# A change to a kernel

A Trainium2 kernel in raw Bass. Each change is traced through the code before it is run; then its result is given, and at the end why.

## The inputs

From the reference program:

~~~python
D_MODEL = 1024
BATCH = 1
SEQ = 256
DEPTH = 2
CTX_LEN = 256
GRID_W = 64
N_BRANCH = 4
BRANCH_W = D_MODEL // 2
RET_HEADS = 4
RET_DH = BRANCH_W // RET_HEADS
RET_CHUNK = 128
SC_KERNEL = 3
CF_KERNEL = 31
ATT_HEADS = 8
ATT_KV_HEADS = 2
ATT_DH = BRANCH_W // ATT_HEADS
ATT_KV_W = ATT_KV_HEADS * ATT_DH
ATT_BLOCK = 128
WINDOW = 128
ROPE_BASE = 10000.0
ROPE_AXIS_FREQS = ATT_DH // 4
EPS = 1e-6
NEG_INF = -1e30
IN_NAMES = ('ret_q', 'ret_k', 'ret_v', 'ret_z',
            'sc_b', 'sc_c', 'sc_x', 'sc_z',
            'cf_glu', 'cf_z',
            'att_q', 'att_k', 'att_v', 'att_z',
            'merge_gates')
IN_SIZES = (BRANCH_W, BRANCH_W, BRANCH_W, BRANCH_W,
            BRANCH_W, BRANCH_W, BRANCH_W, BRANCH_W,
            2 * BRANCH_W, BRANCH_W,
            BRANCH_W, ATT_KV_W, ATT_KV_W, BRANCH_W,
            N_BRANCH * D_MODEL)
IN_TOTAL = sum(IN_SIZES)
N_MIXERS = 2
N_A = (DEPTH + 1) // 2
N_B = DEPTH // 2
D_RNN = D_MODEL
RG_BLOCKS = 4
def setup_inputs(seed=0):
    out = dict(first_inputs(seed))
    for name, value in second_inputs(seed + 1).items():
        if name != "x":
            out[name + "_2"] = value
    return out
def setup_inputs(seed=0):
    import zlib
    import numpy as np
    out = dict(_drawn_inputs(seed))
    spreads = {}
    factors = {'cf_conv_b': 6.894,
     'cf_ln_b': 8.0,
     'att_sink': 8.0,
     'ffn_conv_b_2': 7.082,
     'rg_conv_b_2': 4.303,
     'rg_ba_2': 48.635,
     'rg_bx_2': 22.341,
     'gla_b_alpha_2': 8.0}
    for name, (base, spread) in spreads.items():
        noise = np.random.default_rng([zlib.crc32(name.encode()), seed]).standard_normal(out[name].shape)
        drawn = base * np.exp(spread * noise) if base else spread * noise
        out[name] = jnp.asarray(drawn.astype(out[name].dtype))
    for name, factor in factors.items():
        out[name] = (out[name] * factor).astype(out[name].dtype)
    return out
~~~

## The kernel

This version passes the check below. Parts that the changes do not touch are left out, as marked.

~~~python
from contextlib import ExitStack
import numpy as np
import concourse.bass as bass
from concourse import mybir
F32 = mybir.dt.float32
F32R = mybir.dt.float32r
ACT = mybir.ActivationFunctionType
ALU = mybir.AluOpType
AX_X = mybir.AxisListType.X
P = 128
D = 1024
KT = D // P
S = 256
ST = S // P
BW = 512
BT = BW // P
# ... lines 17 to 20 left out
SC_K, CF_K, FF_K, RG_K = 3, 31, 3, 4
# ... lines 22 to 35 left out
LATE_N = S + 2
# ... lines 37 to 40 left out
MERGE_ORDER = ("sc", "ret", "att", "cf")
PARAMS = dict(norm_w=2 * 8, gn_w=2 * 4, sc_w=2 * 4 * SC_K, cf_w=2 * 4 * CF_K, cf_b=2 * 4, ln_w=2 * 4, ln_b=2 * 4,
# ... lines 43 to 47 left out
START = 4
# ... lines 49 to 52 left out
    at, out = 0, {}
# ... lines 54 to 57 left out
PARAM_AT, N_PARAM = offsets(PARAMS)
TABLE_AT, N_TABLE = offsets(TABLES)
# ... lines 60 to 62 left out
    def does(self, *names):
        self.n += 1
        for name in names:
            assert name not in self.now, name
            self.now[name] = self.n
        return self.sem, 1
    def did(self, name):
        if name in self.now:
            return self.sem, self.now[name]
        return self.sem, (self.known[name] if self.known is not None else 1)
def program(nc, io, counts):
    ctx = ExitStack()
    with ctx:
        def sbuf(name, cols, dtype=F32):
            return ctx.enter_context(nc.sbuf_tensor(name, [P, cols], dtype))
# ... lines 78 to 81 left out
        vector = Steps(sem("vector_done"), counts["vector"])
        scalar = Steps(sem("scalar_done"), counts["scalar"])
        def emptied(name):
# ... lines 85 to 95 left out
        params_landed, early_landed, tables_landed = sem("params_landed"), sem("early_landed"), sem("tables_landed")
        start_landed = [sem(f"start_landed{i}") for i in range(2 * START)]
        c_rows_landed, c2_landed, shapes_landed = sem("c_rows_landed"), sem("c2_landed"), sem("shapes_landed")
        x_landed, late_landed, out_landed = sem("x_landed"), sem("late_landed"), sem("out_landed")
# ... lines 100 to 108 stand in the diff
            at, n = PARAM_AT[name]
            ap = params[:, at:at + n]
# ... lines 111 to 117 left out
        def table(name):
            at, n = TABLE_AT[name]
            return tables[:, at:at + n]
# ... lines 121 to 126 left out
        at = TABLE_AT["ahead"][0]
# ... lines 128 to 148 left out
        s_br = carve(2288, BT, 2 * S)
        f_br = carve(4336, BT, 2 * S)
# ... lines 151 to 153 left out
        z_sil = dict(ret=carve(8432, BT, 2 * S), att=carve(10480, BT, 2 * S), cf=carve(12528, BT, 2 * S))
        merged = carve(8432, KT, 2 * S)
        att_k, att_ks = carve(14576, 2 * S), carve(15088, 2 * S)
        att_v = carve(15600, 2 * ST, P)
        state = carve(16112, HEADS, 2, P)
        branch = dict(ret=ret_o, sc=s_br, cf=f_br, att=att_o)
        def merged_part(l, lo, k):
            if l:
                return (h_lo if lo else h_hi)[:, k, S:2 * S]
            if k < 6:
                at = (0, 2288, 6384)[k // 2] + 4 * S * (k % 2) + 2 * S * lo
                return arena_r[:, at:at + 2 * S]
            return (h_lo if lo else h_hi)[:, k, 0:2 * S]
# ... lines 167 to 172 stand in the diff
        def row_of(i):
            return arena[:, 17408 + 2 * P * i:17408 + 2 * P * i + 2 * P]
        start_scratch = carve(16384, D)
# ... lines 176 to 194 left out
        act_t = work[0:4]
# ... lines 196 to 200 left out
        small = sbuf("small", 256)
# ... lines 202 to 204 left out
        soft_p = small[:, 56:80]
        k_decay = small[:, 80:112].rearrange("p (l d t h) -> p l d t h", l=2, d=2, t=2)
        nsink = small[:, 112:128].rearrange("p (l h) -> p l h", l=2)
        lp = [small[:, 128 + 24 * i:152 + 24 * i] for i in range(4)]
        log_g = small[:, 224:240].rearrange("p (l d h) -> p l d h", l=2, d=2)
        lam8, lam8n = small[:, 240:248], small[:, 248:256]
        warm = sbuf("warm", 16)
        mods = sbuf("mods", 2 * 48 + 2 * 16 + 2 * 48 + 2 * 32 + 24 + 28)
        mod1 = [mods[:, 48 * l:48 * l + 48].rearrange("p (n v) -> p n v", v=2) for l in range(2)]
        gain1 = [mods[:, 96 + 16 * l:112 + 16 * l].rearrange("p (n v) -> p n v", v=2) for l in range(2)]
        mod2 = [mods[:, 128 + 48 * l:176 + 48 * l] for l in range(2)]
        gain2 = [mods[:, 224 + 32 * l:256 + 32 * l].rearrange("p (q t) -> p q t", q=4) for l in range(2)]
# ... lines 217 to 227 left out
        def bank(name):
            return psum[bank_at[name] % BANKS]
# ... lines 230 to 240 left out
        def section(l, name, i, run):
            tiles = (f"att_k {l}", f"att_v {l}") if name == "att_kv" else [f"{name} {l}.{2 * i + j}" for j in range(2)]
            split_cols(f"w {name} {l}.{i}", tiles, io["w_in"][l], IN_COL[name] + 256 * i, run)
        def split_until(tile):
            i = unit_of[tile]
            u = i
            for v in range(i + 1, min(i + AHEAD + 1, len(w_units))):
                if w_units[v][2] != "rg late" or w_units[i][2] == "rg late":
                    u = v
            return u
        pairs = KT // 2 * len(MERGE_ORDER)
        mods = [("mod", 0, c) for c in range(16, 24)] + [("mod", 1, c) for c in range(24)]
# ... lines 253 to 275 left out
        for l in range(2):
            run = f"in {l}"
# ... lines 278 to 280 left out
            for i in range(2):
                section(l, "cf_g", i, run)
                section(l, "cf_a", i, run)
            for a in ("ret_q", "ret_k", "ret_v", "att_q"):
# ... lines 285 to 293 stand in the diff
                    section(l, a, i, run)
# ... lines 295 to 334 left out
        ffn_slabs(1)
# ... lines 336 to 341 stand in the diff
            return carve(SLAB * i, 2, D)
        slab_of = {name: n for n, (name, _, _) in enumerate(stream)}
# ... lines 344 to 350 left out
        def _(pe):
# ... lines 352 to 356 left out
            def open_bank(name):
# ... lines 358 to 360 left out
                if n >= BANKS:
                    pe.wait_ge(*emptied(order[n - BANKS]))
# ... lines 363 to 365 left out
            def keep_clock(n):
                b = state_["bank"]
                if b >= BANKS:
                    pe.wait_ge(*emptied(order[b - BANKS]))
                for _ in range(n):
                    pe.matmul(psum[b % BANKS][:, 0:S], ones, tables[:, 0:S], start=True, stop=True)
            def tile(name, w, c0, rhs, n, free=None):
                out = open_bank(name)
                nk = w.shape[1]
                for k in range(nk):
                    m = pe.matmul(out[:, 0:n], w[:, k, c0:c0 + P], rhs(k), start=k == 0, stop=k == nk - 1)
                m.then_inc(*tensor.does("filled " + name, *([f"used {free}"] if free else [])))
# ... lines 378 to 393 left out
            def project(name, n, hi=part(h_hi, 0), lo=part(h_lo, 0), ready=None, tiles=KT):
                w = unit(name)
                out = open_bank(name)
                for k in range(tiles):
                    if ready:
                        ready(k)
                    m = three_products(out[:, 0:n], w, k, hi(k, n), lo(k, n), k == 0, k == tiles - 1)
                m.then_inc(*tensor.does("filled " + name, w[2]))
# ... lines 402 to 412 left out
            def turn_tokens(name, src, tiles):
                pe.wait_ge(*scalar.did("rows " + name))
                out = open_bank("turned " + name)
                for t in range(tiles):
                    m = pe.transpose(out[:, P * t:P * t + P], src[:, P * t:P * t + P], ident)
                m.then_inc(*tensor.does("filled turned " + name))
            def shift_rows(i):
                pe.wait_ge(start_landed[i], 16)
                w = start_slot(i)
                out = open_bank(f"shift row {i}")
                for k in range(KT):
                    m = pe.matmul(out[0:2, 0:256], csil[:, k, 0:2], w[:, k, :], start=k == 0, stop=k == KT - 1)
                m.then_inc(*tensor.does(f"filled shift row {i}"))
            def shift_cols(i):
                pe.wait_ge(*scalar.did(f"shift row {i}"))
                out = open_bank(f"shift {i}")
                for j in range(2):
                    m = pe.transpose(out[:, 2 * j:2 * j + 2], row_of(i)[0:2, P * j:P * j + P], ident[0:2, 0:2])
                m.then_inc(*tensor.does(f"filled shift {i}"))
# ... lines 432 to 450 left out
            for l in range(2):
                nx = 2 * S if l == 0 else S
                groups = (0, 1) if l == 0 else (0,)
                if l == 0:
                    pe.wait_ge(early_landed, 16)
                    shift_rows(0)
# ... lines 457 to 470 stand in the diff
                    pe.wait_ge(tables_landed, 16)
                    for name in todo[GROUP:]:
                        project(name, nx)
                else:
# ... lines 475 to 478 left out
                    pe.wait_ge(*scalar.did("shift hi n1 1"))
                    pe.wait_ge(*vector.did("shift lo n1 1"))
# ... lines 481 to 493 left out
                for n in range(BT):
                    project(f"att_q {l}.{n}", nx)
                    if n == 0:
# ... lines 497 to 508 stand in the diff
                        pe.wait_ge(*scalar.did(f"ret_k {l}.{hd}"))
# ... lines 510 to 518 left out
                for hd in range(HEADS):
                    out = open_bank(f"state {l}.{hd}")
                    for d in range(2):
                        pe.wait_ge(*vector.did(f"k_wt {l}.{ST - 1}.{d}"))
# ... lines 523 to 535 left out
                def ret_out(hd, g):
# ... lines 537 to 548 left out
                                          start=False, stop=d == 1)
# ... lines 550 to 556 stand in the diff
                ret_out(*units[-1])
                att = [(g, t, q) for g in groups for t in range(BT) for q in range(ST)]
                def att_scores(i):
                    g, t, q = att[i]
                    keys = 0 if g == 0 else S
                    for s in range(2):
# ... lines 563 to 565 left out
                        out = open_bank(name)
# ... lines 567 to 576 stand in the diff
                        name = f"at {l}.{i}.{s}"
# ... lines 578 to 596 left out
                pe.wait_ge(*scalar.did(f"att_v {l}"))
                att_scores(0)
# ... lines 599 to 610 stand in the diff
                    pe.wait_ge(*scalar.did(f"ret_o {l}.{hd}.{groups[-1]}"))
# ... lines 612 to 862 left out
        def _(act):
            def evacuate(name, dst, func=ACT.Copy, also=(), last=True, **kw):
                act.wait_ge(*tensor.did("filled " + name))
                names = list(also) + ([f"emptied {name}"] if last else [])
                src = bank(name)[0:dst.shape[0], 0:int(np.prod(dst.shape[1:]))]
                if len(dst.shape) == 3:
                    src = src.rearrange("p (a b) -> p a b", a=dst.shape[1])
                return nc.scalar.activation(dst, src, func, **kw)\
                    .then_inc(*scalar.does(*names))
# ... lines 872 to 883 left out
            def first_units(tile):
                split_to(unit_of[tile] + PARTS - 1)
# ... lines 886 to 901 left out
            def projected(name, dst, func=ACT.Copy, also=(), **kw):
                split_to(split_until(name))
                return evacuate(name, dst, func, also, **kw)
# ... lines 905 to 921 left out
            def shift_row(i):
                evacuate(f"shift row {i}", row_of(i)[0:2, :], also=[f"shift row {i}"])
            def shift_col(i):
                name = f"shift {i}"
                act.wait_ge(*tensor.did("filled " + name))
                for j in range(2):
                    a = nc.scalar.activation(mod1[0][:, 2 * i + j, :], bank(name)[:, 2 * j:2 * j + 2], ACT.Identity,
                                             bias=param("b_mod", 2)[:, 0, 2 * i + j:2 * i + j + 1])
                a.then_inc(*scalar.does("emptied " + name, f"shift col {i}"))
            def modulated(name, groups, shift, before=None):
                for k in range(KT):
                    if before:
                        before(k)
                    act.wait_ge(*vector.did(f"normed {name}.{k}"))
                    for g in groups:
                        a = nc.scalar.activation(h_hi[:, k, S * g:S * g + S], dve_t[k % 4][:, S * g:S * g + S],
# ... lines 938 to 948 stand in the diff
                    a = nc.scalar.activation(c_rows[:, v, :], c_rows[:, v, :], ACT.Silu)
                a.then_inc(*scalar.does(f"c rows {n}"))
# ... lines 951 to 983 stand in the diff
                        else ("u", 2, ACT.Sigmoid, ACT.Sigmoid)
                    if l == 0:
                        split_to(split_until(name))
# ... lines 987 to 992 left out
                def normed_high(part, g, k):
                    act.wait_ge(*vector.did(f"normed {part}.{k}"))
                    nc.scalar.activation(h_hi[:, k, S * g:S * g + S], normed_at(g, k), ACT.Identity,
                                         bias=mod1[1][:, k, g:g + 1]).then_inc(*scalar.does(f"hi {part}.{k}"))
# ... lines 997 to 1031 left out
                        turned_v(BT - 1)
                projected(f"att_k {l}", att_k, also=[f"att_k {l}"])
# ... lines 1034 to 1050 stand in the diff
                        for d in range(2):
                            a = nc.scalar.activation(act_t[hd % 2][:, S * d:S * d + S],
                                                     table("q_pos")[:, S * d:S * d + S], ACT.Exp,
                                                     scale=log_g[:, l, d, hd:hd + 1])
                        a.then_inc(*scalar.does(f"q_dec {l}.{hd}"))
                        act.wait_ge(*vector.did(f"expo {l}.{hd}"))
                        nc.scalar.activation(act_t[2 + hd % 2][:], stat2[:], ACT.Exp)\
                            .then_inc(*scalar.does(f"decay {l}.{hd}"))
# ... lines 1059 to 1061 left out
                att = [(g, t, q) for g in groups for t in range(BT) for q in range(ST)]
                def att_turned(i):
                    nb = 4 - 2 * att[i][0]
                    for s in range(2):
# ... lines 1066 to 1076 stand in the diff
                        n = 2 * S - S * g
                        o = 2 * (i % 2)
                        act.wait_ge(*vector.did(f"att_m {l}.{i}"))
                        for s in range(2):
# ... lines 1081 to 1083 left out
                            nc.scalar.activation(exps[o + s][:, 0:n], bank(name)[:, 0:n], ACT.Exp, scale=ATT_SCALE,
                                                 bias=soft_m[:, o + s:o + s + 1], accum_out=soft_s[:, o + s:o + s + 1])\
                                .then_inc(*scalar.does(f"att_e {l}.{i}.{s}", "emptied " + name))
# ... lines 1087 to 1095 stand in the diff
                    for n in ns:
                        projected(f"{a}_z {l}.{n}", z_sil[a][:, n, 0:nx], ACT.Silu, [f"{a}_z {l}.{n}"])
                def high_parts(b):
                    for t in range(BT):
# ... lines 1100 to 1107 stand in the diff
                        .then_inc(*scalar.does(f"sq gv {l}.{hd}"))
# ... lines 1109 to 1119 left out
                for a in ("ret", "att"):
                    for n in range(BT):
                        act.wait_ge(*scalar.did(f"{a}_z raw {l}.{n}"))
                        nc.scalar.activation(z_sil[a][:, n, 0:nx], z_sil[a][:, n, 0:nx], ACT.Silu)\
                            .then_inc(*scalar.does(f"{a}_z {l}.{n}"))
# ... lines 1125 to 1313 left out
            for n in range(KT):
# ... lines 1315 to 1317 left out
                nc.scalar.activation(sq8[:, n, :], bank(name)[:, 0:S], ACT.Square)\
                    .then_inc(*scalar.does(name, "emptied " + name))
# ... lines 1320 to 1326 left out
        def _(dve):
            def step(ins, *names):
                ins.then_inc(*vector.does(*names))
            def after(name):
                dve.wait_ge(*vector.did(name))
            def filled(name):
                dve.wait_ge(*tensor.did("filled " + name))
            def settled():
                dve.wait_ge(vector.sem, vector.n)
            def inverse(name, n):
                settled()
# ... lines 1338 to 1344 stand in the diff
                    for g in groups:
                        sl = slice(S * g, S * g + S)
                        ins = nc.vector.scalar_tensor_tensor(dve_t[k % 4][:, sl], xT[:, k, sl], gain(k, g),
                                                             stat2[:, sl], ALU.mult, ALU.mult)
                        step(ins, *([f"normed {name}.{k}"] if g == groups[-1] else []))
                def low(i):
                    dve.wait_ge(*scalar.did(f"hi {name}.{i}"))
                    after(f"normed {name}.{i}")
                    for g in groups:
                        sl = slice(S * g, S * g + S)
# ... lines 1355 to 1373 stand in the diff
                                                    ALU.mult, ALU.subtract), f"lo {name}.{k}")
            def shift_low(name, hi, lo, shift):
                dve.wait_ge(*scalar.did(f"shift hi {name}"))
                step(nc.vector.tensor_tensor(lo[:, :, 0:2], bcast(shift, 2), hi[:, :, 0:2].bitcast(F32), ALU.subtract),
                     f"shift lo {name}")
            def late_scale(name):
                filled(name)
                step(nc.vector.tensor_copy(late_bias(name), bank(name)[:, 0:1]))
                out = bank(name)[:, 2:LATE_N]
# ... lines 1383 to 1390 stand in the diff
                    u = fed["n"]
                    n, half, _ = w_units[u]
# ... lines 1393 to 1404 left out
            def split_for(tile):
                split_to(split_until(tile))
            def first_units(tile):
                split_to(unit_of[tile] + PARTS - 1)
            def bcast(ap, n):
# ... lines 1410 to 1449 stand in the diff
                if kind == "mod":
# ... lines 1451 to 1464 left out
            def start_blocks_done(i):
                dve.wait_ge(start_landed[i], 16)
                for j in range(2):
                    modulate_block("mod", 0, 2 * i + j, start_blocks(i)[:, j, :], start_scratch)
                vector.now[f"start mod {i}"] = vector.n
            def modulation1(l, a, b):
                step(nc.vector.scalar_tensor_tensor(gain1[l][:, a:b, :], mod1[l][:, 8 + a:8 + b, :], 1.0,
                                                    bcast(param("norm_w", 2)[:, l, a:b], 2), ALU.add, ALU.mult),
                     f"gain1 {l}.{a}")
                after(f"gain1 {l}.{a}")
            def modulation2(l):
                after(f"ada {l}.47")
                g = param("norm_g", 2, 4)
                for q in range(2):
                    c = 24 * q
                    step(nc.vector.scalar_tensor_tensor(gain2[l][:, 2 * q, :], mod2[l][:, c + 8:c + 16], 1.0,
# ... lines 1481 to 1506 stand in the diff
                dve.wait_ge(tables_landed, 16)
                def grouped(ap):
                    return ap.rearrange("p (g s) -> p g s", g=ng)
                def short_in(n, late):
# ... lines 1511 to 1516 left out
                    dve.wait_ge(*scalar.did(f"sc_c {l}.{n}"))
                    filled(name)
                    out = bank(name)
                    if late:
                        ins = nc.vector.scalar_tensor_tensor(cx[l][:, n, 0, 1:S + 1], out[:, 2:LATE_N], late_bias(name),
                                                             act_t[n % 2][:, 0:S], ALU.add, ALU.mult)
                    else:
                        ins = nc.vector.tensor_tensor(cx[l][:, n, 0:ng, 1:S + 1], grouped(out[:, 0:nx]),
# ... lines 1525 to 1613 left out
                for k in range(CF_K):
                    for n in range(BT):
# ... lines 1616 to 1623 left out
                        else:
                            after(f"cf {l}.{n}.{k - 1}")
# ... lines 1626 to 1641 stand in the diff
                    name = f"kT {l}.{t}"
# ... lines 1643 to 1664 left out
                for n, (hd, g) in enumerate(units):
                    if g == 0:
                        if hd:
                            dve.wait_ge(*scalar.did(f"decay {l}.{hd - 1}"))
# ... lines 1669 to 1677 left out
                        for d in range(2):
                            ins = nc.vector.tensor_tensor(dve_t[hd % 2][:, S * d:S * d + S], ret_q[:, hd, 0:S],
                                                          act_t[hd % 2][:, S * d:S * d + S], ALU.mult)
                            step(ins, *([f"q_wt {l}.{hd}"] if d else []))
                        dve.wait_ge(*scalar.did(f"decay {l}.{hd}"))
                    name = f"rs {l}.{hd}.{g}"
                    filled(name)
                    if n >= 2:
# ... lines 1686 to 1691 stand in the diff
                    g, t, q = att[i]
# ... lines 1693 to 1713 left out
                def att_weights(i):
# ... lines 1715 to 1725 left out
                    for s in range(2):
                        if i >= 2:
                            dve.wait_ge(*tensor.did(f"filled at {l}.{i - 2}.{s}"))
                        step(nc.vector.tensor_scalar(dve_t[2 * (i % 2) + s][:, 0:n], exps[o + s][:, 0:n],
                                                     soft_e[:, 4 + s:5 + s], None, ALU.mult), f"att_p {l}.{i}.{s}")
                def att_store(i):
                    g, t, q = att[i]
                    name = f"ao {l}.{i}"
                    filled(name)
# ... lines 1735 to 1754 stand in the diff
                    step(nc.vector.scalar_tensor_tensor(ret_o[:, hd, 0:nx], bank(name)[:, 0:nx], -1.0 / P,
                                                        ret_o[:, hd, 0:nx], ALU.mult, ALU.add),
# ... lines 1757 to 1759 left out
                for t in range(BT):
# ... lines 1761 to 1770 stand in the diff
                    for t in range(BT):
                        low_part(f"br {l}.{b}.{t}", branch_lo[b][:, t, 0:nx], branch[b][:, t, 0:nx],
# ... lines 1773 to 2073 left out
    return dict(tensor=tensor.now, vector=vector.now, scalar=scalar.now)
# ... lines 2075 to 2087 left out
    row, col = (i // 64).astype(np.float32), (i % 64).astype(np.float32)
# ... lines 2089 to 2143 left out
    _, counts = build(None)
# ... lines 2145 to 2148 left out
~~~

## The check

Each version is built for the chip and then run in the instruction-level simulator with its race detector on. The run must end, and the outputs must be finite and agree with the reference within bounds. A version can fail by a data race, a semaphore race, a deadlock, NaN or inf, wrong values, a read of memory that it has not written, or a refusal by the build. The simulator fills memory that was never written with NaN and refuses most reads of bytes that still belong to an earlier tile.

## Change 1, to the kernel above

~~~diff
--- before.py
+++ after.py
@@ -100,9 +100,9 @@
         ring = [sbuf(f"ring{i}", SLAB) for i in range(RING)]
         params, tables = sbuf("params", N_PARAM), sbuf("tables", N_TABLE)
         xT = sbuf("xT", KT * 2 * S)[:].rearrange("p (t s) -> p t s", t=KT)
-        h_parts = [sbuf(n, KT * (2 * S + 4), F32R)[:].rearrange("p (t s) -> p t s", t=KT) for n in ("h_hi", "h_lo")]
-        h_hi, h_lo = (h[:, :, 2:2 + 2 * S] for h in h_parts)
-        g_hi, g_lo = (h[:, :, 0:LATE_N] for h in h_parts)
+        h_parts = [sbuf(n, KT * (2 * S + 16), F32R)[:].rearrange("p (t s) -> p t s", t=KT) for n in ("h_hi", "h_lo")]
+        h_hi, h_lo = (h[:, :, 16:16 + 2 * S] for h in h_parts)
+        g_hi, g_lo = (h[:, :, 14:14 + LATE_N] for h in h_parts)
         w_hi, w_lo = ([sbuf(f"{n}{i}", KT * P, F32R)[:].rearrange("p (t n) -> p t n", t=KT) for i in range(PARTS)]
                       for n in ("w_hi", "w_lo"))
         def param(name, *dims):
@@ -167,6 +167,11 @@
         def parts_of(at):
             return arena_r[:, at:at + BT * 2 * S].rearrange("p (t s) -> p t s", t=BT)
         branch_hi = parts_of(16656)
+        z_sil["sc"] = carve(16656, BT, 2 * S)
+        def z_part(l, a, n):
+            if l == 0:
+                return z_sil[a][:, n, :]
+            return f_br[:, n, S:2 * S] if a == "sc" else z_sil[a][:, n, 0:S]
         branch_lo = dict(ret=parts_of(6384), sc=parts_of(2288), cf=parts_of(4336), att=parts_of(0))
         x1_hi, x1_lo = (arena_r[:, c:c + KT * LATE_N].rearrange("p (t s) -> p t s", t=KT)
                         for c in (8432, 8432 + KT * LATE_N))
@@ -285,9 +290,9 @@
                 for i in range(2):
                     section(l, a, i, run)
             section(l, "att_kv", 0, run)
-            for i in range(2):
-                section(l, "sc_b", i, run)
-                section(l, "sc_z", i, run)
+            for n in ("sc_b", "sc_z"):
+                for i in range(2):
+                    section(l, n, i, run)
             run = f"merge {l}"
             for a in ("ret_z", "att_z", "cf_z"):
                 for i in range(2):
@@ -336,6 +341,13 @@
         def first_tiles(l):
             return [f"{n} {l}.{2 * i + j}" for a, b in (("sc_c", "sc_x"), ("cf_g", "cf_a")) for i in range(2)
                     for n in (a, b) for j in range(2)]
+        def side_tiles(l):
+            names = [f"{n} {l}.{i}" for n in ("sc_b", "sc_z", "ret_z", "att_z") for i in range(BT)]
+            first, mid = (2, (1, 3)) if l == 0 else (2 * BT, ())
+            rest = names[first + len(mid):]
+            steps = (1 + (l == 0)) * 2 * BT + 1
+            in_step = [rest[len(rest) * i // steps:len(rest) * (i + 1) // steps] for i in range(steps)]
+            return names[:first], dict(zip(mid, names[first:])), in_step
         def start_slot(i):
             return carve(SLAB * i, KT, 256)
         def start_blocks(i):
@@ -457,14 +469,12 @@
                     sum_all("n1 0", 2 * S, KT)
                     shift_cols(0)
                     shift_rows(1)
-                    shift_rows(2)
                     shift_cols(1)
                 def later_shifts(k):
-                    if k == 2:
-                        shift_cols(2)
-                        shift_rows(3)
-                    if k == 4:
-                        shift_cols(3)
+                    if k in (2, 4):
+                        shift_rows(1 + k // 2)
+                    if k in (3, 5):
+                        shift_cols(1 + k // 2)
                 todo = first_tiles(l)
                 if l == 0:
                     project_group(todo[:GROUP], nx, both_parts("n1 0"), before=later_shifts)
@@ -497,12 +507,11 @@
                         turn_tokens(f"ret_v {l}.{BT - 1}", act_t[(BT - 1) % 2], 2 * ST)
                 project(f"att_k {l}", 2 * S)
                 project(f"att_v {l}", 2 * S)
-                for i in range(2):
-                    for n in ("sc_b", "sc_z"):
-                        for j in range(2):
-                            project(f"{n} {l}.{2 * i + j}", nx)
-                            if (n, i, j) == ("sc_b", 0, 0):
-                                turn_tokens(f"att_v {l}", act_t[0], 2 * ST)
+                first, in_ret, in_step = side_tiles(l)
+                for name in first:
+                    project(name, nx)
+                    if name == first[0]:
+                        turn_tokens(f"att_v {l}", act_t[0], 2 * ST)
                 for t in range(ST):
                     out = open_bank(f"kT {l}.{t}")
                     for hd in range(HEADS):
@@ -550,7 +559,9 @@
                     m.then_inc(*tensor.does("filled " + name))
                 for n, (hd, g) in enumerate(units):
                     ret_scores(hd, g)
-                    if n == 1:
+                    if n in in_ret:
+                        project(in_ret[n], nx)
+                    elif n == 1:
                         keep_clock(8)
                     if n:
                         ret_out(*units[n - 1])
@@ -567,10 +578,6 @@
                         pe.matmul(out[:, 0:2 * S - keys], att_q[rows, t, S * g + P * q:S * g + P * q + P],
                                   k_src[rows, keys:2 * S], start=True, stop=True)\
                             .then_inc(*tensor.does("filled " + name))
-                def gate_of(i):
-                    every = len(att) // (2 * BT)
-                    n = i // every
-                    return (("ret", "att")[n // BT], l, n % BT) if i % every == 0 and n < 2 * BT else None
                 def att_turn(i):
                     g, t, q = att[i]
                     for s in range(2):
@@ -599,12 +606,15 @@
                 for i in range(len(att) + 2):
                     if i + 1 < len(att):
                         att_scores(i + 1)
-                    if gate_of(i):
-                        project("%s_z %d.%d" % gate_of(i), nx)
+                    side = in_step[i] if i < len(in_step) else []
+                    for name in side[:1]:
+                        project(name, nx)
                     if i >= 2:
                         att_out(i - 2)
-                    if i == 1:
-                        keep_clock(5 if l == 0 else 11)
+                    for name in side[1:]:
+                        project(name, nx)
+                    if l and i == 1:
+                        keep_clock(11)
                     if 1 <= i <= len(att):
                         att_turn(i - 1)
                 for hd in range(HEADS):
@@ -938,11 +948,9 @@
                                                  ACT.Identity, bias=shift(k, g))
                     a.then_inc(*scalar.does(f"hi {name}.{k}"))
             def start_shift(k):
-                if k == 2:
-                    shift_col(2)
-                    shift_row(3)
-                if k == 4:
-                    shift_col(3)
+                if k in (4, 6):
+                    shift_row(k // 2)
+                    shift_col(k // 2)
             def silu_rows(n):
                 act.wait_ge(c_rows_landed, 16 * n)
                 for v in range(2):
@@ -951,33 +959,29 @@
             act.wait_ge(params_landed, 16)
             nc.scalar.activation(small[:, 32:56], param("c_vec"), ACT.Silu).then_inc(*scalar.does("csil"))
             silu_rows(1)
-            at = PARAM_AT["decay"][0]
-            both = params[:, at:at + 24]
-            nc.scalar.activation(lp[0], both, ACT.Abs).then_inc(*scalar.does("lp abs"))
-            act.wait_ge(*scalar.did("lp abs"))
-            nc.scalar.activation(lp[1], lp[0], ACT.Exp, scale=-1.0).then_inc(*scalar.does("lp exp"))
             for l in range(2):
                 nx = 2 * S if l == 0 else S
                 groups = (0, 1) if l == 0 else (0,)
                 if l == 0:
                     act.wait_ge(early_landed, 16)
-                    shift_row(0)
                     act.wait_ge(x_landed, 32)
-                    square_all("n1 0", 2 * S, KT, lambda k: xT[:, k, :])
+                    square_all("n1 0", 2 * S, KT, lambda k: xT[:, k, :], also=lambda k: k == 3 and shift_row(0))
                     deviation("n1 0", 2 * S, D)
                     shift_col(0)
                     shift_row(1)
-                    first_units("sc_c 0.0")
-                    shift_row(2)
+                    split_to(1)
                     shift_col(1)
+                    split_to(3)
                     modulated("n1 0", (0, 1), lambda k, g: mod1[0][:, k, g:g + 1], start_shift)
                 act.wait_ge(shapes_landed, 16 * (l + 1))
                 if l == 0:
                     act.wait_ge(tables_landed, 16)
                     act.wait_ge(c2_landed, 16)
                     nc.scalar.activation(c2_row, c2_row, ACT.Silu).then_inc(*scalar.does("c2 row"))
-                    act.wait_ge(*vector.did("k_exps"))
-                    nc.scalar.activation(small[:, 80:112], small[:, 80:112], ACT.Exp).then_inc(*scalar.does("k_decay"))
+                    at = PARAM_AT["decay"][0]
+                    nc.scalar.activation(lp[0], params[:, at:at + 24], ACT.Abs).then_inc(*scalar.does("lp abs"))
+                    act.wait_ge(*scalar.did("lp abs"))
+                    nc.scalar.activation(lp[1], lp[0], ACT.Exp, scale=-1.0).then_inc(*scalar.does("lp exp"))
                 def first_out(kind, n, late):
                     name = f"{kind} {l}.{n}"
                     freed, to, func, late_func = ("cx", 0, ACT.Copy, ACT.Identity) if kind == "sc_c" \
@@ -1034,17 +1038,25 @@
                 projected(f"att_v {l}", act_t[0][:], also=[f"rows att_v {l}"])
                 split_to(split_until(f"sc_b {l}.0"))
                 evacuate(f"turned att_v {l}", att_v, also=[f"att_v {l}"])
-                for n in range(BT):
-                    split_to(split_until(f"sc_z {l}.{n}"))
-                    if n >= 2:
-                        act.wait_ge(*vector.did(f"branch {l}.sc.{n - 2}"))
-                    evacuate(f"sc_z {l}.{n}", act_t[n % 2][:, 0:nx], ACT.Silu, [f"sc_z {l}.{n}"])
+                first, in_ret, in_step = side_tiles(l)
+                def side_out(name):
+                    split_to(split_until(name))
+                    a, n = name.split("_z ")[0], int(name.split(".")[1])
+                    if a in z_sil:
+                        evacuate(name, z_part(l, a, n), also=[f"{a}_z raw {l}.{n}"])
+                for name in first:
+                    side_out(name)
+                if l == 0:
+                    act.wait_ge(*vector.did("k_exps"))
+                    nc.scalar.activation(small[:, 80:112], small[:, 80:112], ACT.Exp).then_inc(*scalar.does("k_decay"))
                 for hd in range(HEADS):
                     evacuate(f"state {l}.{hd}", state[:, hd, :, :], also=[f"state {l}.{hd}"])
                 units = [(hd, g) for hd in range(HEADS) for g in groups]
                 def ret_evacuate(hd, g):
                     evacuate(f"ro {l}.{hd}.{g}", ret_o[:, hd, S * g:S * g + S], also=[f"ret_o {l}.{hd}.{g}"])
                 for n, (hd, g) in enumerate(units):
+                    if n in in_ret:
+                        side_out(in_ret[n])
                     if g == 0:
                         if hd >= 2:
                             act.wait_ge(*vector.did(f"q_wt {l}.{hd - 2}"))
@@ -1066,11 +1078,6 @@
                         if i >= 1:
                             act.wait_ge(*tensor.did(f"filled ao {l}.{i - 1}"))
                         evacuate(f"at {l}.{i}.{s}", act_t[2 + s][:, 0:P * nb], also=[f"att_t {l}.{i}.{s}"])
-                def gate_of(i):
-                    every = len(att) // (2 * BT)
-                    n = i // every
-                    return (("ret", "att")[n // BT], l, n % BT) if i % every == 0 and n < 2 * BT else None
-                first_units(f"ret_z {l}.0")
                 for i in range(len(att) + 1):
                     if i < len(att):
                         g, t, q = att[i]
@@ -1087,9 +1094,8 @@
                         act.wait_ge(*vector.did(f"att_sk {l}.{i}"))
                         nc.scalar.activation(soft_e[:, o:o + 2], soft_d[:, o:o + 2], ACT.Exp)\
                             .then_inc(*scalar.does(f"att_se {l}.{i}"))
-                    if gate_of(i):
-                        a, _, n = gate_of(i)
-                        projected(f"{a}_z {l}.{n}", z_sil[a][:, n, 0:nx], also=[f"{a}_z raw {l}.{n}"])
+                    for name in in_step[i] if i < len(in_step) else ():
+                        side_out(name)
                     if i >= 1:
                         att_turned(i - 1)
                 def gates(a, ns):
@@ -1100,8 +1106,12 @@
                         act.wait_ge(*vector.did(f"branch {l}.{b}.{t}"))
                         nc.scalar.activation(branch_hi[:, t, 0:nx], branch[b][:, t, 0:nx], ACT.Copy)\
                             .then_inc(*scalar.does(f"hi br {l}.{b}.{t}"))
+                split_to(split_until(f"att_z {l}.{BT - 1}"))
+                for n in range(BT):
+                    act.wait_ge(*scalar.did(f"sc_z raw {l}.{n}"))
+                    nc.scalar.activation(z_part(l, "sc", n), z_part(l, "sc", n), ACT.Silu)\
+                        .then_inc(*scalar.does(f"sc_z {l}.{n}"))
                 high_parts(MERGE_ORDER[0])
-                split_to(split_until(f"att_z {l}.{BT - 1}"))
                 for hd in range(HEADS):
                     act.wait_ge(*vector.did(f"gd {l}.{hd}"))
                     nc.scalar.activation(act_t[hd][:, 0:nx], ret_o[:, hd, 0:nx], ACT.Square)\
@@ -1338,7 +1348,7 @@
                 dve.wait_ge(*scalar.did(f"dev {name}"))
                 step(nc.vector.reciprocal(stat2[:, 0:n], stat[:, 0:n]), f"rinv {name}")
                 after(f"rinv {name}")
-            def normed(name, groups, gain, shift, pairs=None):
+            def normed(name, groups, gain, shift):
                 def tile(k):
                     if k >= 4:
                         after(f"lo {name}.{k - 4}")
@@ -1355,19 +1365,7 @@
                         ins = nc.vector.scalar_tensor_tensor(h_lo[:, i, sl], dve_t[i % 4][:, sl], shift(i, g),
                                                              h_hi[:, i, sl].bitcast(F32), ALU.add, ALU.subtract)
                         step(ins, *([f"lo {name}.{i}"] if g == groups[-1] else []))
-                if pairs:
-                    for k in range(0, KT, 2):
-                        pairs(k)
-                        tile(k)
-                        tile(k + 1)
-                        low(k)
-                        low(k + 1)
-                    return
-                for k in range(KT + 2):
-                    if k < KT:
-                        tile(k)
-                    if k >= 2:
-                        low(k - 2)
+                return tile, low
             def late_low(name, src, gain, hi, lo, k):
                 dve.wait_ge(*scalar.did(f"hi {name}.{k}"))
                 step(nc.vector.scalar_tensor_tensor(lo[:, k, 2:LATE_N], src, gain, hi[:, k, 2:LATE_N].bitcast(F32),
@@ -1383,8 +1381,13 @@
                 step(nc.vector.tensor_tensor(out, out, stat2[:, 0:S], ALU.mult), f"scaled {name}")
             def normed2(name, l, q):
                 inverse(name, S)
-                normed(name, (0,), lambda k, g: gain2[l][:, q, k:k + 1],
-                       lambda k, g: mod2[l][:, 12 * q + k:12 * q + k + 1])
+                tile, low = normed(name, (0,), lambda k, g: gain2[l][:, q, k:k + 1],
+                                   lambda k, g: mod2[l][:, 12 * q + k:12 * q + k + 1])
+                for k in range(KT + 2):
+                    if k < KT:
+                        tile(k)
+                    if k >= 2:
+                        low(k - 2)
             fed = dict(n=0)
             def split_to(last):
                 while fed["n"] <= last:
@@ -1410,40 +1413,6 @@
                 return ap.unsqueeze(2).broadcast_to([ap.shape[0], ap.shape[1], n])
             dve.wait_ge(params_landed, 16)
             dve.wait_ge(early_landed, 16)
-            at = PARAM_AT["decay"][0]
-            both = params[:, at:at + 24]
-            dve.wait_ge(*scalar.did("lp exp"))
-            step(nc.vector.tensor_scalar(lp[0], lp[1], 2.0, None, ALU.add), "lp0")
-            after("lp0")
-            step(nc.vector.reciprocal(lp[2], lp[0]), "lp1")
-            after("lp1")
-            step(nc.vector.tensor_tensor(lp[1], lp[1], lp[2], ALU.mult), "lp2")
-            after("lp2")
-            step(nc.vector.tensor_tensor(lp[2], lp[1], lp[1], ALU.mult), "lp3")
-            after("lp3")
-            step(nc.vector.tensor_scalar(lp[3], lp[2], 1.0 / 15, 1.0 / 13, ALU.mult, ALU.add), "lp4")
-            for i, d in enumerate((11, 9, 7, 5, 3, 1)):
-                after(f"lp{4 + 2 * i}")
-                step(nc.vector.tensor_tensor(lp[3], lp[3], lp[2], ALU.mult), f"lp{5 + 2 * i}")
-                after(f"lp{5 + 2 * i}")
-                step(nc.vector.tensor_scalar(lp[3], lp[3], 1.0 / d, None, ALU.add), f"lp{6 + 2 * i}")
-            after("lp16")
-            step(nc.vector.scalar_tensor_tensor(lp[3], lp[1], 2.0, lp[3], ALU.mult, ALU.mult), "lp17")
-            step(nc.vector.tensor_scalar(lp[0], both, -1.0, 0.0, ALU.mult, ALU.max), "lp18")
-            after("lp18")
-            step(nc.vector.tensor_tensor(soft_p, lp[0], lp[3], ALU.add), "soft_p")
-            after("soft_p")
-            step(nc.vector.tensor_scalar(small[:, 224:240], soft_p[:, 0:16], -1.0, None, ALU.mult), "log_g")
-            step(nc.vector.tensor_scalar(lam8, soft_p[:, 16:24], 8.0, None, ALU.mult), "lam8")
-            step(nc.vector.tensor_scalar(lam8n, soft_p[:, 16:24], -8.0, None, ALU.mult), "lam8n")
-            step(nc.vector.tensor_scalar(small[:, 112:128], param("sink"), -1.0, None, ALU.mult), "nsink")
-            after("log_g")
-            for l in range(2):
-                for d in range(2):
-                    for t in range(ST):
-                        ins = nc.vector.tensor_scalar(k_decay[:, l, d, t, :], log_g[:, l, d, :],
-                                                      table("k_pos")[:, 2 * d + t:2 * d + t + 1], None, ALU.mult)
-                        step(ins, *(["k_exps"] if (l, d, t) == (1, 1, 1) else []))
             scratch_written = []
             def modulate_block(kind, l, c, w, scratch):
                 name = f"{kind} {l}.{c}"
@@ -1481,26 +1450,69 @@
                                                         g[:, l, 2 * q, :], ALU.add, ALU.mult))
                     step(nc.vector.tensor_tensor(gain2[l][:, 2 * q + 1, :], mod2[l][:, c + 16:c + 24],
                                                  g[:, l, 2 * q + 1, :], ALU.mult), *([f"gain2 {l}"] if q else []))
+            def decays():
+                at = PARAM_AT["decay"][0]
+                both = params[:, at:at + 24]
+                dve.wait_ge(*scalar.did("lp exp"))
+                step(nc.vector.tensor_scalar(lp[0], lp[1], 2.0, None, ALU.add), "lp0")
+                after("lp0")
+                step(nc.vector.reciprocal(lp[2], lp[0]), "lp1")
+                after("lp1")
+                step(nc.vector.tensor_tensor(lp[1], lp[1], lp[2], ALU.mult), "lp2")
+                after("lp2")
+                step(nc.vector.tensor_tensor(lp[2], lp[1], lp[1], ALU.mult), "lp3")
+                after("lp3")
+                step(nc.vector.tensor_scalar(lp[3], lp[2], 1.0 / 15, 1.0 / 13, ALU.mult, ALU.add), "lp4")
+                for i, d in enumerate((11, 9, 7, 5, 3, 1)):
+                    after(f"lp{4 + 2 * i}")
+                    step(nc.vector.tensor_tensor(lp[3], lp[3], lp[2], ALU.mult), f"lp{5 + 2 * i}")
+                    after(f"lp{5 + 2 * i}")
+                    step(nc.vector.tensor_scalar(lp[3], lp[3], 1.0 / d, None, ALU.add), f"lp{6 + 2 * i}")
+                after("lp16")
+                step(nc.vector.scalar_tensor_tensor(lp[3], lp[1], 2.0, lp[3], ALU.mult, ALU.mult), "lp17")
+                step(nc.vector.tensor_scalar(lp[0], both, -1.0, 0.0, ALU.mult, ALU.max), "lp18")
+                after("lp18")
+                step(nc.vector.tensor_tensor(soft_p, lp[0], lp[3], ALU.add), "soft_p")
+                after("soft_p")
+                step(nc.vector.tensor_scalar(small[:, 224:240], soft_p[:, 0:16], -1.0, None, ALU.mult), "log_g")
+                step(nc.vector.tensor_scalar(lam8, soft_p[:, 16:24], 8.0, None, ALU.mult), "lam8")
+                step(nc.vector.tensor_scalar(lam8n, soft_p[:, 16:24], -8.0, None, ALU.mult), "lam8n")
+                step(nc.vector.tensor_scalar(small[:, 112:128], param("sink"), -1.0, None, ALU.mult), "nsink")
+                after("log_g")
+                for l in range(2):
+                    for d in range(2):
+                        for t in range(ST):
+                            ins = nc.vector.tensor_scalar(k_decay[:, l, d, t, :], log_g[:, l, d, :],
+                                                          table("k_pos")[:, 2 * d + t:2 * d + t + 1], None, ALU.mult)
+                            step(ins, *(["k_exps"] if (l, d, t) == (1, 1, 1) else []))
             for l in range(2):
                 nx = 2 * S if l == 0 else S
                 groups = (0, 1) if l == 0 else (0,)
                 ng = len(groups)
                 settled()
                 if l == 0:
+                    dve.wait_ge(early_landed, 16)
                     dve.wait_ge(*scalar.did("c rows 1"))
                     start_blocks_done(START)
                     start_blocks_done(START + 1)
                     dve.wait_ge(x_landed, 32)
-                    inverse(f"n1 {l}", 2 * S)
-                    first_units(f"sc_c {l}.0")
-                def start_gain(k):
-                    if k >= 4:
-                        start_blocks_done(START + k // 2)
-                    after(f"start mod {START + k // 2}")
-                    modulation1(0, k, k + 2)
-                if l == 0:
-                    normed("n1 0", (0, 1), lambda k, g: gain1[0][:, k, g:g + 1], lambda k, g: mod1[0][:, k, g:g + 1],
-                           start_gain)
+                    inverse("n1 0", 2 * S)
+                    tile, low = normed("n1 0", (0, 1), lambda k, g: gain1[0][:, k, g:g + 1], lambda k, g: mod1[0][:, k, g:g + 1])
+                    for k in (0, 2, 4, 6):
+                        if k > 2:
+                            start_blocks_done(START + k // 2)
+                            low(k - 2)
+                            low(k - 1)
+                        after(f"start mod {START + k // 2}")
+                        modulation1(0, k, k + 2)
+                        tile(k)
+                        tile(k + 1)
+                        if k == 2:
+                            split_to(3)
+                            low(0)
+                            low(1)
+                    low(KT - 2)
+                    low(KT - 1)
                 step(nc.vector.memset(cx[l][:, :, 0:ng, 0:1], 0.0), f"cx z0 {l}")
                 step(nc.vector.memset(cx[l][:, :, 0:ng, S + 1:S + 2], 0.0), f"cx z1 {l}")
                 dve.wait_ge(shapes_landed, 16 * (l + 1))
@@ -1626,16 +1638,18 @@
                             step(nc.vector.scalar_tensor_tensor(dst, src, cw[:, l, k, n:n + 1], dst, ALU.mult, ALU.add),
                                  name)
                 settled()
-                for n in range(BT):
-                    name = f"sc_b {l}.{n}"
-                    split_for(f"sc_z {l}.{n}")
-                    filled(name)
-                    step(nc.vector.tensor_tensor(s_br[:, n, 0:nx], bank(name)[:, 0:nx], s_br[:, n, 0:nx], ALU.mult),
-                         f"sb {l}.{n}", "emptied " + name)
-                    dve.wait_ge(*scalar.did(f"sc_z {l}.{n}"))
-                    after(f"sb {l}.{n}")
-                    step(nc.vector.tensor_tensor(s_br[:, n, 0:nx], s_br[:, n, 0:nx], act_t[n % 2][:, 0:nx], ALU.mult),
-                         f"branch {l}.sc.{n}")
+                first, in_ret, in_step = side_tiles(l)
+                def side_in(name):
+                    if name.startswith("sc_b"):
+                        n = int(name.split(".")[1])
+                        filled(name)
+                        step(nc.vector.tensor_tensor(s_br[:, n, 0:nx], bank(name)[:, 0:nx], s_br[:, n, 0:nx], ALU.mult),
+                             f"sb {l}.{n}", "emptied " + name)
+                for name in first:
+                    split_for(name)
+                    side_in(name)
+                if l == 0:
+                    decays()
                 settled()
                 dve.wait_ge(*scalar.did("k_decay"))
                 for t in range(ST):
@@ -1686,6 +1700,10 @@
                         dve.wait_ge(*tensor.did("filled ro %d.%d.%d" % (l, *units[n - 2])))
                     step(nc.vector.tensor_tensor(dve_t[2 + n % 2][:], bank(name)[:], act_t[2 + hd % 2][:], ALU.mult),
                          f"ret_p {l}.{hd}.{g}", "emptied " + name)
+                    if n in in_ret:
+                        split_for(in_ret[n])
+                    if n - 1 in in_ret:
+                        side_in(in_ret[n - 1])
                 settled()
                 att = [(g, t, q) for g in groups for t in range(BT) for q in range(ST)]
                 def att_max(i):
@@ -1735,20 +1753,23 @@
                     step(nc.vector.tensor_copy(att_o[:, t, S * g + P * q:S * g + P * q + P], bank(name)[:, 0:P]),
                          f"att_o {l}.{i}", "emptied " + name)
                 dve.wait_ge(*tensor.did("filled ro %d.%d.%d" % (l, *units[-1])))
-                first_units(f"ret_z {l}.0")
-                every = len(att) // (2 * BT)
                 for i in range(len(att) + 3):
                     if i < len(att):
                         att_max(i)
-                        if i % every == 0:
-                            n = i // every
-                            split_for("%s_z %d.%d" % (("ret", "att")[n // BT], l, n % BT))
+                    for name in in_step[i] if i < len(in_step) else ():
+                        split_for(name)
                     if 1 <= i <= len(att):
                         att_weights(i - 1)
                     if i >= 3:
                         att_store(i - 3)
                 settled()
+                def gate_branch(a, n):
+                    dve.wait_ge(*scalar.did(f"{a}_z {l}.{n}"))
+                    step(nc.vector.tensor_tensor(branch[a][:, n, 0:nx], branch[a][:, n, 0:nx], z_part(l, a, n),
+                                                 ALU.mult), f"branch {l}.{a}.{n}")
                 split_for(f"att_z {l}.{BT - 1}")
+                for n in range(BT):
+                    gate_branch("sc", n)
                 for hd in range(HEADS):
                     name = f"gm {l}.{hd}"
                     filled(name)
@@ -1761,10 +1782,6 @@
                     step(nc.vector.scalar_tensor_tensor(f_br[:, t, 0:nx], bank(name)[:, 0:nx], -1.0 / BW,
                                                         f_br[:, t, 0:nx], ALU.mult, ALU.add),
                          f"ld {l}.{t}", *(["emptied " + name] if t == BT - 1 else []))
-                def gate_branch(a, n):
-                    dve.wait_ge(*scalar.did(f"{a}_z {l}.{n}"))
-                    step(nc.vector.tensor_tensor(branch[a][:, n, 0:nx], branch[a][:, n, 0:nx], z_sil[a][:, n, 0:nx],
-                                                 ALU.mult), f"branch {l}.{a}.{n}")
                 split_for(f"cf_z {l}.0")
                 split_for(f"cf_z {l}.1")
                 def low_parts(b):
~~~

### Trace

1. The diff, in order:
- `h_parts` rows go from 516 to 528 columns. `h` starts at 16, `g` at 14.
- `z_sil["sc"]` is at arena 16656. `z_part` picks it, or for layer 1 the upper half of `f_br`.
- The weight stream becomes all `sc_b`, then all `sc_z`. `side_tiles` is new.
- Tensor: `shift_rows(2)` and `shift_rows(3)` move inside the first group. The side tiles move to `first`, `in_ret` and `in_step`, and two `keep_clock` calls shrink.
- Scalar: `shift_row(0)` sits inside the squares, `first_units` becomes `split_to(1)` and `split_to(3)`, and the `lp` steps and `k_decay` come later. `sc_z` is kept raw, then Silu in place.
- Vector: `normed` returns `tile, low`, `decays()` is a function, `side_in` and `gate_branch("sc")` are new.

2. `h_parts`: 16+512 = 528 fits exactly. `g` spans 14 to 272, so `g[2]` is `h[0]`, as before. Growth is 8·12·4·2 = 768 bytes per partition; the full total cannot be formed from the printed lines.

3. `side_tiles`, layer 0: `first` is `sc_b` 0 and 1, `in_ret` is {1: `sc_b` 2, 3: `sc_b` 3}. The rest is 12 tiles over 17 steps: step 0 is 12·1//17 = 0, empty; step 1 holds one (`sc_z` 0); step 16 holds `att_z` 3. Layer 1: `first` is 8 tiles, the rest 8 over 9 steps, step 8 holding `att_z` 3. The tensor loop has len+2 trips, scalar len+1, vector len+3, so all reach the last step. The consumption order equals the stream order `sc_b`, `sc_z`, `ret_z`, `att_z`.

4. Does raw `sc_z` at 16656 damage `state` (16112 to 17136)? In layer 0 the first `sc_z` is projected at attention step 1, after `ret_out(*units[-1])`. `evacuate` waits `filled sc_z 0.0`, and the Trainium skill's TensorE page states that matmuls complete in program order, so every read of `state` is over. `row_of` (17408 up) was last read by `shift_cols(3)`, also earlier on that queue. What other views lie above 17136 is left out in part.

5. `branch_hi` shares 16656 with `z_sil["sc"]`. Tile t of `high_parts("sc")` waits `branch {l}.sc.{t}`, whose increment is on the very instruction that reads `z_part(l, "sc", t)`. Slice t is the same 512 columns in both. Closed.

6. Layer 1 puts `sc_z` in `f_br[:, n, 256:512]`. The printed `f_br` and `branch_lo["cf"]` accesses of layer 1 stop at nx = 256. Layer 0's last readers are merge matmuls, ahead of `filled sc_z 1.n`. Destination and bank slice are both [128, 256]. The convolution's destination is left out in part.

7. Is `s_br` read too soon by the new gate? The `sb` steps are many instructions earlier, and `settled()` after the attention loop waits for every vector increment. The Silu in place waits `sc_z raw`, and `gate_branch` waits `sc_z`. `s_br` and the z operand are both SBUF. For `ret`, `att` and `cf` `z_part` gives the old slices.

8. The old `sc_z` use of `act_t[0:2]` carried waits on `branch` n−2. What now protects `q_dec` writing `act_t[0]` and `[1]`? The scalar queue first evacuates `state`, whose matmuls waited `k_wt`, a late vector count; the token turns were tensor work ahead of it. Both reader engines are covered.

9. Start, vector against scalar: vector k=0 makes tiles 0,1; k=2 makes 2,3, then `split_to(3)`, `low(0)`, `low(1)`. Scalar does `split_to(3)` before `modulated`, so the high weights exist. At k=4 vector runs `low(2)`, `low(3)`, then tiles 4,5; tile 4 needs `lo 0`, done. At k=6 it runs `low(4)`, `low(5)`, tiles 6,7, then the last lows. Scalar at 4 does `shift_row(2)`, `shift_col(2)`, giving columns 4,5 just before use; at 6 it does pair 3, giving 6,7.

10. Tensor meets these: before k=2 `shift_rows(2)`, k=3 `shift_cols(2)`, k=4 `shift_rows(3)`, k=5 `shift_cols(3)`. `shift_cols(2)` needs scalar past hi 3, which needs only vector tiles 2,3. `shift_cols(3)` needs hi 5, which needs tile 5; and the k=4 product ahead needs `lo 4`, which vector does before tile 6. No cycle.

11. Banks there: row 0, the sum, shift 0, row 1 and shift 1 take 0 to 4; the group takes 5 to 4+G; `shift 3` is number G+8 and needs number G emptied with 8 banks. With G = 4 that is shift 1, already emptied by scalar. `GROUP` is left out; `split_to(3)` prepares exactly four tiles, and a group of five would stall. The pairing of `sc_c`, `sc_x` by two fits four.

12. Later readers of the start slots: the `cx` memsets follow `low(7)`, hence hi 7, `shift_col(3)` and the filled `shift 3`; all start-slot matmuls are finished by then.

13. `decays()`: `lp abs`, `lp exp` come after tables landed, and vector waits `lp exp`. Vector's `tables_landed` wait precedes `k_pos`. Scalar waits `k_exps` after its `first` splits, then writes `k_decay`; vector waits it before the `k_wt` work. Scalar's reads of `log_g` are after `k_exps`, whose count is later than `log_g`. `decays` needs no scalar step after that wait, so there is no cycle.

14. Retention, n=1: tensor fills `rs`, projects `sc_b` 2, then `ro` 0. Vector splits at n=1 and drains at n=2, after `ret_p` 2, whose wait on `ro` 0 comes after that projection. n=3 and 4 repeat it. The last key is 3 of 8 units, so the drain trip exists.

15. Attention now has six banks a step: two scores, side, out, two turns. Side i needs score 0 of i emptied, by scalar step i before `side_out`. Out i−2 needs score 1 of i. Turn 0 of i−1 needs side i−1, scalar step i−1. Turn 1 needs out i−3, stored at vector step i with no need of that turn. At step 16 vector splits before `att_weights(15)`. No cycle.

16. `square_all(..., also=...)` has its definition left out and untouched; its callable is taken at face value. `side_out` on `sc_b` names falls outside `z_sil` and only splits.

17. No fault follows from the printed lines. The riskiest access is raw `sc_z` over `state` and `branch_hi`, closed by the wait in `evacuate` and by `branch {l}.sc.{t}`. The residual risk is an unprinted arena view or group size. The forecast is a pass.

Verdict before the run: it passes the check (chance of passing: 77 in 100).

### Result

The version failed with a data race.

~~~text
RaceCondition: Single-core race (core 0)
READ(mods) without proper synchronization with prior op WRITE(mods) which is Activation instruction #19, but this READ is only synchronized with Activation instructions through #16.
Prior Instruction I-13948 : ACT Activation wait:S[tensor_done]>=12 out=[dt.float32@mods_set+4:[[340, 128], [1, 2]]] in=[dt.float32@bank4_set:[[512, 128], [1, 2]], dt.float32@params_set+338:[[1142, 128], [1, 1]], 1, 0] func=ActivationFunctionType.Identity 
Current Instruction I-13961 : ACT Activation wait:S[vector_done]>=17 out=[dt.float32r@h_hi_set+1072:[[4224, 128], [1, 256]]] in=[dt.float32@work6_set:[[512, 128], [1, 256]], dt.float32@mods_set+4:[[340, 128], [1, 1]], 1, 0] func=ActivationFunctionType.Identity 
~~~

## Trying a fix

The earlier write, `mods` +4 with two columns, is `shift_col(1)`, j=0, Activation #19. The later read is `modulated` at k=2, g=0: `h_hi` +1072 = 2·528+16, with bias `mods` +4. Its wait, `vector_done` >= 17, is `normed n1 0.2`. Formerly `low(0)` and `low(1)` preceded `tile(2)`, so that wait carried `hi n1 0.0`, behind `shift_col(1)`. The change puts `tile(2)` and `tile(3)` before `low(0)`; coverage ends at #16, likely `shift_row(1)`, through `shift_cols(1)`. Queue order alone does not make the bias visible. The same slip stands at k=4 and k=6: the moved `shift_col(2)` and `shift_col(3)` follow hi 3 and hi 5, the newest steps their `normed` waits carry. Scalar must wait for its own `shift col`; `start_shift` serves all three, keeping the new vector order.

~~~diff
--- before.py
+++ after.py
@@ -952,4 +952,6 @@
                     shift_row(k // 2)
                     shift_col(k // 2)
+                if k in (2, 4, 6):
+                    act.wait_ge(*scalar.did(f"shift col {k // 2}"))
             def silu_rows(n):
                 act.wait_ge(c_rows_landed, 16 * n)
~~~

Each wait names an increment on the second activation of `shift_col`, earlier on the same queue, so both columns are complete before k and k+1 read them, and no cycle arises. No count or space changes. Columns 0 and 1 are covered by the wait in `shift_col(1)`. The vector lows wait on hi, behind these writes. What remains is a second fault hidden by this early stop, in a moved evacuation or an arena view; a pass is likelier than not. Chance of passing: 76 in 100.

The patched version passed the check.

The pass confirms that Scalar's wait for its own `shift col` orders the reported pair; k=4 and k=6 were not tested alone, and the patched version was not run on a chip. It is a cure and keeps the new vector order. The same wait could stand in `modulated`. The attribution of #16 to `shift_row(1)` stays a guess at left-out lines.

## Why change 1 failed

On ScalarE and VectorE, same-engine issue order does not order a read after a write: a wait has to cover the producer's increment or that of a later compute instruction of the same engine, or an explicit drain has to stand between. The Trainium skill's VectorE page reports stale reads of a ScalarE accumulator output used as the next op's `scale`. Before the change the `hi` waits in `low` supplied that cover. In the reported pair at least four `hi` activations lie between, so harm on a chip is unclear (not run).

The trace in hindsight. Step 9 went wrong: "Scalar at 4 does `shift_row(2)`, `shift_col(2)`, giving columns 4,5 just before use". It took an earlier place in Scalar's queue as completion before the next read. The reported read, at k=2, it did not check. It tested vector's new order for deadlock and never asked which wait stands between `shift_col` and the `ACT.Identity` that reads `mod1[0]`.

The gaps at k=4 and k=6 are not in the message; the patched version closes them with the same wait.

Step 10 covered cycles only. Step 1 said two `keep_clock` calls shrink: one became an `elif`, and the other keeps its 11 but runs only in layer 1. Step 1 also said that `shift_rows(3)` moves inside the first group: it already stood there at k == 2, and the diff moves it to k == 4. Step 12 called the `cx` memsets readers; a memset writes. Step 15 counted six banks in every attention step; a step without a side tile, such as step 0, opens fewer. Step 17's finding of no fault falls with step 9.

To carry over. When a change moves a producer relative to its same-engine consumer, or reorders another engine's steps whose semaphore the consumer waits on, recompute whether a wait before the read still covers the increment of a compute instruction at or after the producer. On ScalarE and VectorE, queue order alone does not close a read after a write.
